# A change to a kernel

A Trainium2 kernel in raw Bass. Each change is traced through the code before it is run; then its result is given, and at the end why.

## The inputs

From the reference program:

~~~python
D_MODEL = 1024
BATCH = 1
SEQ = 512
DEPTH = 2
GRID_W = 64
CTX_LEN = 256
N_EVEN = (DEPTH + 1) // 2
N_ODD = DEPTH // 2
EPS = 1e-6
ROPE_BASE = 10000.0
RET_HEADS = 4
RET_DK = 128
RET_DV = 128
RET_CHUNK = 128
RET_QK = RET_HEADS * RET_DK
RET_VW = RET_HEADS * RET_DV
LRU_WIDTH = 512
LRU_BLOCKS = 8
LRU_BLOCK = LRU_WIDTH // LRU_BLOCKS
LRU_CONV = 4
LRU_C = 8.0
AB_SPLITS = (RET_QK, 2 * RET_QK, 2 * RET_QK + RET_VW, 2 * RET_QK + 2 * RET_VW,
             2 * RET_QK + 2 * RET_VW + LRU_WIDTH)
AB_IN = 2 * RET_QK + 2 * RET_VW + 2 * LRU_WIDTH
AB_MIX = RET_VW + LRU_WIDTH
MLA_HEADS = 16
MLA_NOPE = 64
MLA_ROPE = 32
MLA_V = 64
MLA_Q_RANK = 384
MLA_KV_RANK = 256
MLA_IN = MLA_Q_RANK + MLA_KV_RANK + MLA_ROPE
MLA_Q_BLOCK = 128
MLA_SCALE = (MLA_NOPE + MLA_ROPE) ** -0.5
MOE_GROUPS = 4
MOE_PER_GROUP = 8
MOE_EXPERTS = MOE_GROUPS * MOE_PER_GROUP
MOE_TOPK = 2
MOE_HIDDEN = 512
MOE_BLOCK = 128
kernel_name = 'hybrid_retention_rglru_mla_hmoe_dit'
~~~

The reference program's inputs, by name, type and shape:

~~~text
x: float32 [1, 512, 1024]
c: float32 [1, 1024]
ctx: float32 [1, 256, 1024]
c_ctx: float32 [1024]
ada_w: float32 [2, 1024, 6144]
ada_b: float32 [2, 6144]
norm_g: float32 [2, 2, 1024]
ab_w_in: float32 [1, 1024, 3072]
ab_w_out: float32 [1, 1024, 1024]
ret_decay_logit: float32 [1, 2, 4]
lru_conv_w: float32 [1, 4, 512]
lru_conv_b: float32 [1, 512]
lru_gate_w: float32 [1, 2, 2, 8, 64, 64]
lru_gate_b: float32 [1, 2, 2, 512]
lru_lambda: float32 [1, 2, 512]
mla_w_in: float32 [1, 1024, 672]
mla_q_norm_g: float32 [1, 384]
mla_kv_norm_g: float32 [1, 256]
mla_w_uq: float32 [1, 384, 1536]
mla_w_ukv: float32 [1, 256, 2048]
mla_w_out: float32 [1, 1024, 1024]
moe_group_w: float32 [2, 1024, 4]
moe_group_b: float32 [2, 4]
moe_expert_w: float32 [2, 1024, 32]
moe_expert_b: float32 [2, 32]
moe_w_gate: float32 [2, 32, 1024, 512]
moe_w_up: float32 [2, 32, 1024, 512]
moe_w_down: float32 [2, 32, 512, 1024]
final_norm_g: float32 [1024]
~~~

## The kernel

This version passes the check below. Parts that the changes do not touch are left out, as marked.

~~~python
import math
from contextlib import ExitStack
import numpy as np
import concourse.bass as bass
from concourse import mybir
F32 = mybir.dt.float32
I32 = mybir.dt.int32
ALU = mybir.AluOpType
ACT = mybir.ActivationFunctionType
AX = mybir.AxisListType.X
P = 128
DM = 1024
# ... lines 13 to 16 left out
KD = DM // P
# ... lines 18 to 33 left out
E = G * EPG
HID = 512
HT_N = HID // P
# ... lines 37 to 41 left out
    def __init__(self, eng, sem, base=0):
        self.eng, self.sem, self.n = eng, sem, base
# ... lines 44 to 62 left out
    def sem(self, name):
        self.sems.append(self.nc.alloc_semaphore(f"{self.tag}_{name}"))
        return self.sems[-1]
# ... lines 66 to 89 left out
def carve(space):
    used = [0]
    def piece(_name, shape):
        size = math.prod(shape[1:])
        part = space[:, used[0]:used[0] + size]
        used[0] += size
# ... lines 96 to 101 left out
class RowNorm:
# ... lines 103 to 111 left out
    def square(self, act, t):
        nc, col = self.nc, slice(t, t + 1)
# ... lines 114 to 121 left out
    def inverse(self, dve, link, t):
        col = slice(t, t + 1)
        dve.wait_ge(self.root_done, t + 1)
        refined_rsqrt(self.nc, link, self.rstd[:, col], self.root[:, col], self.ms[:, col], self.tmp[:, col])
class NormRoute(RowNorm):
    def __init__(self, nc, c, a, s, layer, sub, t0, x_half, h_out, h_stored, sb, logits, side, hT, ring):
        super().__init__(nc, c, a, s, t0, lambda eng, t: x_half(eng, 2 * t + 1), sb)
        self.layer, self.sub, self.h_out, self.h_stored, self.hT, self.ring = layer, sub, h_out, h_stored, hT, ring
        self.HB = len(h_stored)
        self.streams = range(1 if t0 else 2)
        S = len(self.streams)
# ... lines 133 to 139 left out
        self.cols = sb("ncols", [P, S, KD])
# ... lines 141 to 148 left out
    def columns(self, t):
        return slice(t % self.ring * P, (t % self.ring + 1) * P)
    def load(self, sp):
        a, layer = self.a, self.layer
        sp.dma_start(self.g[:], a["norm_g"][layer, self.sub:self.sub + 1, :]
                     .to_broadcast([P, DM])).then_inc(self.g_ready, 16)
        for st in self.streams:
            sp.dma_start(self.mb[:, st].rearrange("p r n -> p (r n)"),
                         self.c.mods[st, layer:layer + 1, self.sub * 3 * DM:(self.sub * 3 + 2) * DM]
                         .to_broadcast([P, 2 * DM])).then_inc(self.m_ready, 16)
        for st in self.streams:
            sp.dma_start(self.cols[:, st], self.c.mods[st, layer, self.sub * 3 * DM:(self.sub * 3 + 1) * DM]
                         .rearrange("(p k) -> p k", k=KD)).then_inc(self.cols_ready, 16)
        for part, name in ((slice(0, G), "moe_group"), (slice(G, ROUTES), "moe_expert")):
            n = part.stop - part.start
            sp.dma_start(self.rw[:, :, part], a[name + "_w"][layer].rearrange("(k p) n -> p k n", p=P)).then_inc(self.rw_ready, 16)
            sp.dma_start(self.rows_w[:, :, part], a[name + "_w"][layer].rearrange("(p k) n -> p k n", k=KD)).then_inc(self.cols_ready, 16)
            sp.dma_start(self.rb[:, part], a[name + "_b"][layer:layer + 1, :].to_broadcast([P, n])).then_inc(self.rw_ready, 16)
    def prepare(self, dve, link, eps=True):
        V = self.nc.vector
        S = len(self.streams)
# ... lines 170 to 177 left out
        for st in self.streams:
            product = self.hT[:, :, 0:ROUTES]
            link(V.tensor_tensor(product, self.rows_w[:], self.cols[:, st, :, None].to_broadcast([P, KD, ROUTES]), ALU.mult))
# ... lines 181 to 188 left out
        S = len(self.streams)
# ... lines 190 to 193 left out
    def scale(self, dve, t, half):
        cols = slice(half * 512, (half + 1) * 512)
# ... lines 196 to 199 left out
        self.nc.vector.tensor_tensor(self.h[:, t % self.HB, cols], self.c.X[:, self.t0 + t, cols],
                                     self.mb[:, self.stream(t), 1, cols], ALU.mult).then_inc(self.scaled, 1)
# ... lines 202 to 249 left out
        for half in range(2):
# ... lines 251 to 292 left out
def ab_project(nc, c, a, k, hT, rows, u, yT, space, gw, rest):
    with Scope(nc, "abp") as s:
        S = 2
# ... lines 296 to 310 left out
        R, I = ([RI[:, (2 * n + i) * TOK:(2 * n + i + 1) * TOK] for i in range(2)] for n in range(2))
# ... lines 312 to 326 left out
        ORDER = (2, 1, 4, 5, 3)
# ... lines 328 to 335 left out
        SR = len(sum_ring[0])
# ... lines 337 to 394 left out
        def ada_columns(r):
            l, part = divmod(r, PER)
            return l, slice(part * AC, (part + 1) * AC)
        def bias_rows(buf, st):
            return buf[st:P:32, :]
        def load_bias(eng, r, buf, ready):
            l, cols = ada_columns(r)
            for st in range(2):
                eng.dma_start(bias_rows(buf, st), a["ada_b"][l, cols].rearrange("(j n) -> j n", n=512)).then_inc(ready, 16)
        @block.sync
        def _(sp):
# ... lines 406 to 409 left out
            def ada_chunk(r, kk, buf, ready):
                l, cols = ada_columns(r)
                sp.dma_start(buf, a["ada_w"][l, :, cols].rearrange("(p k) n -> p k n", k=KD)[:, kk, :]).then_inc(ready, 16)
# ... lines 413 to 435 left out
            for dg in range(4):
                for half in range(2):
                    src = a["lru_gate_w"][0, dg // 2, dg % 2].rearrange("(c b) i j -> b i c j", b=2)
                    at = (half + dg % 2) % 2
                    sp.dma_start(gw[half * LB:(half + 1) * LB, dg // 2, :, at * LB:(at + 1) * LB],
                                 src[half]).then_inc(gw_ready, 16)
            sp.wait_ge(z_set, 1)
            cleared_to = 0
            for i in range(len(groups)):
# ... lines 445 to 466 left out
                if i in OUT_AT:
                    n = OUT_AT[i]
                    l, cols = ada_columns(ORDER[n])
                    sp.wait_ge(mod_done, n + 1)
                    for st in range(2):
                        sp.dma_start(c.mods[st, l, cols].rearrange("(j n) -> j n", n=512),
# ... lines 473 to 478 left out
        def _(pool):
# ... lines 480 to 502 left out
            for n, (b, lo) in enumerate((b, lo) for b in range(2) for lo in (0, L2)):
                pool.wait_ge(ev_act, C + (b + 1) * NT)
                xr = rows[:, b, CT + lo:CT + lo + L2, :].rearrange("p t (h two n) -> p t h two n", h=RH, two=2)
# ... lines 506 to 515 left out
        def _(pe):
            def ada_step(kk, buf):
                for j in range(4):
                    last = nc.tensor.matmul(aps[32 * j:32 * j + 32, :], sT[:, kk, :], buf[:, j * 512:(j + 1) * 512],
# ... lines 520 to 557 left out
            for i, (b, what) in enumerate(groups):
# ... lines 559 to 577 left out
                if i - C + 1 in BEFORE:
# ... lines 579 to 584 left out
                    for e, (o, m) in enumerate(PARTS):
                        for half in range(2):
                            ch = slice(half * LB, (half + 1) * LB)
# ... lines 588 to 670 left out
        def _(dve):
# ... lines 672 to 674 left out
            def ada_sum(n):
                r, kk = SUMMED[n // KD], n % KD
                buf = sum_ring[n >= KD][n % SR]
# ... lines 678 to 682 left out
                for st, total in enumerate(sums[r]):
                    s_col = sT[:, kk, st:st + 1]
                    if kk == 0:
                        last = V.tensor_scalar(total, buf, s_col, None, ALU.mult)
                    else:
                        last = V.scalar_tensor_tensor(out=total, in0=buf, scalar=s_col, in1=total, op0=ALU.mult, op1=ALU.add)
# ... lines 689 to 706 left out
            for n, lo in enumerate((0, NT // 2)):
                cols = slice(lo, lo + NT // 2)
                dve.wait_ge(root_done, n + 1)
                refined_rsqrt(nc, link, rstd[:, cols], root[:, cols], ms[:, cols], tmp[:, cols])
# ... lines 711 to 725 left out
            cols = mod_cols.rearrange("p n (j r) -> p r j n", r=32)
            V.tensor_copy(shift[:].rearrange("p s (j n) -> p s j n", j=2), cols[:, 0:2, 0:2, :]).then_inc(mod_ready, 1)
            for st in range(2):
                V.scalar_tensor_tensor(out=scale[:, st].rearrange("p (j n) -> p j n", j=2), in0=cols[:, st, 2:4, :], scalar=1.0,
# ... lines 730 to 800 left out
        s.sem(n) for n in ("ready", "io", "e_in", "e_out", "tchain", "lg_ready", "xi_done", "dm_done", "dcols"))
# ... lines 802 to 865 left out
def retention(nc, c, a, k, rows, qT, kT, w, w_ready, ms):
    ORDER = (list(range(NT)), list(range(CT))[::-1] + list(range(CT, NT))[::-1])
# ... lines 868 to 985 left out
def ab_output(nc, c, a, room, rows, yT, w, w_ready, ms, ew):
    with Scope(nc, "abo") as s:
        rT = rows[:, 2].rearrange("p t n -> p (t n)").rearrange("p (h n) -> p h n", h=RH)
        sg = rows[:, 3]
        used = carve(rows[:, 0:2].rearrange("p a t n -> p (a t n)"))
        tmp = [used(f"tmp{i}", [P, 512]) for i in range(2)]
# ... lines 992 to 1003 left out
        homes = {"njunk": used, "nh": used, "nmb": turned}
# ... lines 1005 to 1016 left out
        def _(sp):
            load_gates(sp, c, gate, gate_ready, 0, 0, 2)
            norm.load(sp)
# ... lines 1020 to 1095 left out
def add_gated(nc, dve, link, c, gate, t, half, t0, ps, tmp, mm, x_done):
    st = 1 if t0 + t < CT else 0
    n = 2 * t + half
    cols = slice(half * 512, (half + 1) * 512)
    dve.wait_ge(mm, n + 1)
    link(nc.vector.tensor_tensor(tmp[n % 2][:], ps[n % len(ps)][:], gate[:, st, cols], ALU.mult))
    nc.vector.tensor_tensor(c.X[:, t0 + t, cols], c.X[:, t0 + t, cols], tmp[n % 2][:], ALU.add).then_inc(x_done, 1)
    dve.wait_ge(x_done, n + 1)
def load_gates(sp, c, gate, ready, layer, sub, streams):
    for st in range(streams):
        sp.dma_start(gate[:, st], c.mods[st, layer:layer + 1, (sub * 3 + 2) * DM:(sub * 3 + 3) * DM]
                     .to_broadcast([P, DM])).then_inc(ready, 16)
PIECE = KD * HID
HOME_ROWS, HOME_W, HOME_Y = 4 * NT * QK, KD * DM, LT * TOK
def ab_layer(nc, c, a, k, home, room):
    with Scope(nc, "ab") as s:
# ... lines 1112 to 1124 left out
        pieces = [home[:, i * PIECE:(i + 1) * PIECE] for i in range(6)]
# ... lines 1126 to 1130 left out
def mla_inputs(nc, c, a, hT, k):
# ... lines 1132 to 1135 left out
    with Scope(nc, "mlain") as s:
# ... lines 1137 to 1164 left out
        def copy_out(eng_copy, eng_scale, i, kind, x, b):
            bank = ps[i % RB]
            if kind == "cq":
                return [eng_copy(p[:, x, :], bank[:, 0:QR])]
            if kind == "v":
                return [eng_copy(k.V[:, x, b * 512:(b + 1) * 512], bank[:])]
            if kind == "q":
                return [eng_copy(q[:, x, b * 512:(b + 1) * 512], bank[:])]
            if kind == "k":
# ... lines 1174 to 1207 left out
        def _(pe):
            wv = wkv[:].rearrange("p k (h two n) -> p k h two n", two=2, n=VD)
            def group(i):
                kind, x, b = groups[i]
# ... lines 1212 to 1214 left out
                if kind == "cq":
# ... lines 1216 to 1218 left out
                elif kind == "v":
# ... lines 1220 to 1222 left out
                elif kind == "q":
# ... lines 1224 to 1226 left out
                elif kind == "k":
# ... lines 1228 to 1285 left out
        def _(dve):
# ... lines 1287 to 1293 left out
            def inverse(n, lo, hi, width):
                cols = slice(lo, hi)
                dve.wait_ge(root_done, n)
                rms_rows(V, link, rstd[:, cols], root[:, cols], ms[:, cols], tmp[:, cols], width)
# ... lines 1298 to 1333 left out
def attention(nc, c, a, k):
# ... lines 1335 to 1342 left out
    with Scope(nc, "att") as s:
# ... lines 1344 to 1429 left out
        def _(dve):
# ... lines 1431 to 1437 left out
            def scale(n):
                i = slice(n % R, n % R + 1)
# ... lines 1440 to 1456 left out
def mla_output(nc, c, a, k, ew):
    L = NT - CT
    with Scope(nc, "mlao") as s:
# ... lines 1460 to 1472 left out
        def _(sp):
            norm.load(sp)
# ... lines 1475 to 1546 left out
def routing(nc, c, layer, t0, r, s, take, take_low, banks):
# ... lines 1548 to 1575 left out
        s.sem(n) for n in ("io_ready", "limit_set", "m_done", "pos_done", "rchain", "hots_done", "list_done", "counted", "listed"))
# ... lines 1577 to 1607 left out
    def vector(dve):
# ... lines 1609 to 1638 left out
            link(V.tensor_reduce(into, chosen.rearrange("p k (t e) -> p (k t) e", e=E), AX, ALU.add))
        of_expert(ioE, expert)
        dve.wait_ge(pos_done, 1)
        of_choice(pps.rearrange("p t e -> p (t e)")[:, None, :].to_broadcast([P, 2, T * E]), pos)
        link(V.tensor_reduce(cnt, cps.rearrange("p t e -> p e t"), AX, ALU.add))
        V.tensor_copy(r.cnt[:], cnt).then_inc(counted, 1)
        link(V.tensor_scalar(raw[:, 2 * T:], cnt, -1.0, 0.0, ALU.add, ALU.max))
        link(V.tensor_copy(whole[:], raw))
        link(V.tensor_scalar(shifted[:], whole[:], CAP.bit_length() - 1, None, ALU.arith_shift_right))
        link(V.tensor_copy(full, shifted[:]))
        link(V.tensor_tensor_scan(ends, onesE, blocks, 0.0, ALU.mult, ALU.add))
        link(V.tensor_tensor(starts, ends, blocks, ALU.subtract))
        link(V.scalar_tensor_tensor(out=starts, in0=starts, scalar=float(E - 1), in1=ioE,
                                    op0=ALU.add, op1=ALU.subtract))
        of_expert(starts, start)
        link(V.scalar_tensor_tensor(out=blk, in0=nb, scalar=0.0, in1=start, op0=ALU.is_gt, op1=ALU.mult))
        link(V.tensor_tensor(blk, blk, expert, ALU.add))
        link(V.tensor_tensor(blk, blk, nb, ALU.add))
        link(V.scalar_tensor_tensor(out=row, in0=nb, scalar=-float(CAP), in1=pos, op0=ALU.mult, op1=ALU.add))
        for k in range(2):
            half = slice(k * T, (k + 1) * T)
            link(V.tensor_tensor(blk_hot[:, half, :], iob[:, None, :].to_broadcast([P, T, NB]),
                                 blk[:, half, None].to_broadcast([P, T, NB]), ALU.is_equal))
            V.tensor_tensor(blk_hot[:, half, :], blk_hot[:, half, :], tokid[:, :, None].to_broadcast([P, T, NB]),
                            ALU.mult).then_inc(hots_done, 1)
            V.tensor_tensor(row_hot[:, half, :], iop[:, None, :].to_broadcast([P, T, P]),
                            row[:, half, None].to_broadcast([P, T, P]), ALU.is_equal).then_inc(hots_done, 1)
        link(V.scalar_tensor_tensor(out=r.slot[:, 0:2 * T], in0=blk, scalar=float(CAP), in1=row,
                                    op0=ALU.mult, op1=ALU.add))
        link(V.tensor_tensor(oute, ends[:, None, :].to_broadcast([P, OVB, E]),
                             iob[:, 0:OVB, None].to_broadcast([P, OVB, E]), ALU.is_le))
        link(V.tensor_reduce(ove[:, 0:OVB], oute, AX, ALU.add))
        link(V.tensor_scalar(ove[:, 0:OVB], ove[:, 0:OVB], float(E - 1), None, ALU.min))
        link(V.tensor_copy(ove[:, OVB:OVB + 1], ends[:, E - 1:E]))
        link(V.tensor_copy(r.more[:, 0:OVB + 1], ove))
        dve.wait_ge(list_done, 1)
        V.tensor_scalar(r.tok[:, 0:NB], lps, float(NONE), limit[:, 0:1], ALU.add, ALU.min).then_inc(listed, 1)
    return Routing(gpsimd, tensor, vector, counted, listed)
SLOTS = 3
class ExpertWeights:
    def __init__(self, nc, a, layer, early, freed=(), late=None, y_space=None):
        self.a, self.layer, self.early, self.freed, self.late, self.y_space = a, layer, early, freed, late, y_space
        self.scope = Scope(nc, f"moew{layer}").__enter__()
        self.buf = {}
        self.gu_ready = [self.scope.sem(f"gu_ready{i}") for i in range(SLOTS)]
        self.d_ready = [self.scope.sem(f"d_ready{i}") for i in range(SLOTS)]
        self.h_stored = [self.scope.sem(f"h_stored{i}") for i in range(2)]
        self.place(early)
        for kind, q, space in (*freed, *([late] if late else [])):
            self.buf[kind, q] = space.rearrange("p (k n) -> p k n", k=HT_N if kind == "d" else KD)
    def place(self, pieces):
        for kind, q in pieces:
            shape = [P, HT_N, DM] if kind == "d" else [P, KD, HID]
            self.buf[kind, q] = self.scope.sb(f"w{kind}{q}", shape, side="right")
    def place_rest(self):
# ... lines 1694 to 1709 stand in the diff
    def load_freed(self, sp):
        for kind, q, _space in self.freed:
            self.load(sp, kind, q, q)
    def rows_stored(self, eng, tiles):
        for stored in self.h_stored:
            eng.wait_ge(stored, 16 * (tiles // 2))
    def close(self):
        self.scope.__exit__(None, None, None)
class Further:
    def __init__(self, sync, gpsimd, tensor, scalar, vector):
        self.sync, self.gpsimd, self.tensor, self.scalar, self.vector = sync, gpsimd, tensor, scalar, vector
def further_blocks(nc, c, a, layer, t0, r, s, buf, before):
    T = NT - t0
    OVB = T * 2 - 1
    wg, wu, wd, idx, spare, xg, xT, sg, h, hT, y, xps, gps, ups, hps, yps = buf
    w_ready, idx_done, x_ready, xtr, xt, gu, sg_done, h_done, htr, ht, down, y_done, stored = (
        s.sem(n) for n in ("m_w_ready", "m_idx_done", "m_x_ready", "m_xtr", "m_xt", "m_gu", "m_sg_done", "m_h_done",
                           "m_htr", "m_ht", "m_down", "m_y_done", "m_stored"))
    wg_e = a["moe_w_gate"][layer].rearrange("e (k p) n -> e p k n", p=P)
    wu_e = a["moe_w_up"][layer].rearrange("e (k p) n -> e p k n", p=P)
    wd_e = a["moe_w_down"][layer].rearrange("e (k p) n -> e p k n", p=P)
    ys = c.ys.rearrange("(b p) n -> b p n", p=P)
    def asked(eng):
        return eng.value_load(r.more[0:1, OVB:OVB + 1], min_val=0, max_val=OVB)
    def sync(sp):
        num = asked(sp)
        with sp.If(num > 0):
            before.weights(sp)
            with sp.Fori(0, OVB) as b:
                with sp.If(b < num):
                    e = sp.value_load(r.more[0:1, bass.ds(b, 1)], min_val=0, max_val=E - 1)
                    sp.dma_start(wg[:], wg_e[bass.ds(e, 1)].rearrange("o p k n -> (o p) k n")).then_inc(w_ready, 16)
                    sp.dma_start(wu[:], wu_e[bass.ds(e, 1)].rearrange("o p k n -> (o p) k n")).then_inc(w_ready, 16)
                    sp.dma_start(wd[:], wd_e[bass.ds(e, 1)].rearrange("o p k n -> (o p) k n")).then_inc(w_ready, 16)
                    sp.wait_ge(y_done, b + 1)
                    sp.dma_start(ys[bass.ds(b + E, 1)].rearrange("o p n -> (o p) n"), y[:]).then_inc(stored, 16)
    def gpsimd(pool):
        num = asked(pool)
        with pool.If(num > 0):
            before.rows(pool)
            with pool.Fori(0, OVB) as b:
                with pool.If(b < num):
                    nc.gpsimd.tensor_copy(idx[:], r.tok[:, bass.ds(b + E, 1)]).then_inc(idx_done, 1)
                    pool.wait_ge(idx_done, b + 1)
                    nc.gpsimd.tensor_tensor(spare[:], spare[:], spare[:], ALU.add)
                    nc.gpsimd.indirect_dma_start(xg[:], None, c.h_rows[:, :],
                                                 bass.IndirectOffsetOnAxis(idx[:], 0), bounds_check=TOK - 1,
                                                 oob_is_err=False).then_inc(x_ready, 16)
                    pool.wait_ge(stored, b * 16 + 16)
    def tensor(pe):
        num = asked(pe)
        with pe.If(num > 0):
            with pe.Fori(0, OVB) as b:
                with pe.If(b < num):
# ... lines 1764 to 1775 left out
                    for k in range(HT_N):
# ... lines 1777 to 1779 left out
                    for half in range(2):
                        for k in range(HT_N):
                            last = nc.tensor.matmul(yps[half][:], hT[:, k, :],
                                                    wd[:, k, half * 512:(half + 1) * 512],
                                                    start=(k == 0), stop=(k == HT_N - 1))
# ... lines 1785 to 1798 left out
                    dve.wait_ge(xtr, b + 1)
                    nc.vector.tensor_copy(xT[:, 0:4, :], xps[0][:])
                    nc.vector.tensor_copy(xT[:, 4:8, :], xps[1][:]).then_inc(xt, 1)
                    dve.wait_ge(sg_done, b + 1)
                    nc.vector.tensor_tensor(h[:], sg[:], ups[:], ALU.mult).then_inc(h_done, 1)
                    dve.wait_ge(htr, b + 1)
                    nc.vector.tensor_copy(hT[:], hps[:]).then_inc(ht, 1)
                    dve.wait_ge(down, b + 1)
                    nc.vector.tensor_copy(y[:, 0:512], yps[0][:])
                    nc.vector.tensor_copy(y[:, 512:1024], yps[1][:]).then_inc(y_done, 1)
    return Further(sync, gpsimd, tensor, scalar, vector)
class Before:
    def __init__(self, weights, rows, stores):
        self.weights, self.rows, self.stores = weights, rows, stores
def experts(nc, c, a, layer, t0, r, w):
    with Scope(nc, f"exp{layer}") as s:
        S = len(w.g)
        LOOPS = (E - 1) // S
        H, Q = P // 2, P // 4
        HC = HID // 2
        idx = [s.sb(f"idx{i}", [P, 1], I32) for i in range(S)]
        y_space = s.sb("y", [P, S * DM]) if w.y_space is None else w.y_space
        y = [y_space[:, i * DM:(i + 1) * DM] for i in range(S)]
        spare = s.sb("spare", [1, 1])
        space = c.hT[:].rearrange("p k n -> p (k n)")
        xg = [space[:, i * DM:(i + 1) * DM] for i in range(S)]
        take = carve(space[:, S * DM:])
        xT = take("xT", [P, KD, P])
        sg = take("sg", [P, HID])
        h = take("h", [P, HID])
        hT = take("hT", [P, HT_N, P])
        x_by = [x.rearrange("r (p k) -> r k p", k=KD) for x in xg]
        h_by = h.rearrange("r (k p two) -> r k two p", p=P, two=2)
        xps = [s.ps(f"xps{i}", [P, 4, P]) for i in range(2)]
        gps, ups = s.ps("gps", [P, HID]), s.ps("ups", [P, HID])
        hps = s.ps("hps", [P, HT_N, P])
        yps = [s.ps(f"yps{i}", [P, 512]) for i in range(2)]
        route = routing(nc, c, layer, t0, r, s, carve(space[:, S * DM:]), carve(y_space[:]),
                        (gps, ups, hps[:].rearrange("p k n -> p (k n)"), yps[1][:]))
        x_ready = [s.sem(f"x_ready{i}") for i in range(S)]
        y_free = [s.sem(f"y_free{i}") for i in range(S)]
        (g_used, u_used, d_used, idx_done, xg_set, xg_free, xt_act, xt_dve, xtr, sg_done, h_done, htr, ht_done,
         y_act, y_dve) = (s.sem(n) for n in (
# ... lines 1842 to 1849 stand in the diff
        def all_stored(dve):
            dve.wait_ge(y_free[0], 16 * (len(range(0, E, S)) + 1))
        more = further_blocks(nc, c, a, layer, t0, r, s,
                              (w.g[0], w.u[0], w.d[0], idx[0], spare, xg[0], xT, sg, h, hT, y[0], xps, gps, ups, hps, yps),
                              Before(all_used, all_turned, all_stored))
        block = s.block()
        ys = c.ys.rearrange("(b p) n -> b p n", p=P)
        def turns(eng, turn):
            with eng.Fori(0, LOOPS) as i:
                for q in range(S):
                    turn(i * S + q, q, i)
            for n in range(LOOPS * S, E):
                turn(n, n % S, n // S)
        def rows_of(eng, n):
            return eng.value_load(r.cnt[0:1, bass.ds(n, 1)], min_val=0, max_val=TOK)
        def by_rows(eng, n, work):
            sized(eng, rows_of(eng, n), work)
        def staggered(eng, first, turn, last):
            rows = rows_of(eng, 0)
            first(rows)
            with eng.Fori(0, LOOPS) as i:
                before = rows_of(eng, i * S)
                for q in range(1, S + 1):
                    n = i * S + q
                    rows = rows_of(eng, n)
                    turn(n, q % S, i + q // S, (q - 1) % S, i + (q - 1) // S, rows, before)
                    before = rows
            before = rows_of(eng, LOOPS * S)
            for n in range(LOOPS * S + 1, E):
                rows = rows_of(eng, n)
                turn(n, n % S, n // S, (n - 1) % S, (n - 1) // S, rows, before, follow=n + 1 < E)
                before = rows
            last(E - 1, (E - 1) % S, (E - 1) // S, before)
        def sized(eng, rows, work):
            with eng.If(rows > H):
                work(P)
            with eng.Else():
                with eng.If(rows > Q):
                    work(H)
                with eng.Else():
                    work(Q)
        @block.sync
        def _(sp):
            if w.late:
                w.rows_stored(sp, NT - t0)
                w.load(sp, *w.late[0:2], S - 1)
            else:
                for kind, q in w.rest[:-1]:
                    w.load(sp, kind, q, q)
# ... lines 1899 to 1908 stand in the diff
            gate_up(0, 0)
            AHEAD = (E - S - 1) // S
            with sp.Fori(0, AHEAD) as i:
                for q in range(S):
                    gate_up(i * S + (q + 1), (q + 1) % S)
                    down(i * S + q, q)
            for n in range(AHEAD * S, E - S):
                if n + 1 < E - S:
                    gate_up(n + 1, (n + 1) % S)
                down(n, n % S)
            more.sync(sp)
        @block.gpsimd
        def _(pool):
            route.gpsimd(pool)
            nc.gpsimd.memset(spare[:], 0.0)
            for x in xg:
                nc.gpsimd.memset(x, 0.0).then_inc(xg_set, 1)
            pool.wait_ge(xg_set, S)
            w.rows_stored(pool, NT - t0)
            pool.wait_ge(route.counted, 1)
            def gather(n, q, index, listed=False):
                def work(rows):
                    if listed:
                        pool.wait_ge(route.listed, 1)
                    nc.gpsimd.indirect_dma_start(xg[q][0:rows, :], None, c.h_rows[:, :],
                                                 bass.IndirectOffsetOnAxis(index[0:rows], 0), bounds_check=TOK - 1,
                                                 oob_is_err=False).then_inc(x_ready[q], 16)
                by_rows(pool, n, work)
            def turn(n, q):
                pool.wait_ge(xg_free, n + 1)
                nc.gpsimd.tensor_copy(idx[q][:], r.tok[:, bass.ds(n + S, 1)]).then_inc(idx_done, 1)
                pool.wait_ge(idx_done, n + 1)
                nc.gpsimd.tensor_tensor(spare[:], spare[:], spare[:], ALU.add)
                gather(n + S, q, idx[q])
            for n in range(S):
                gather(n, n, r.tok[:, n:n + 1], listed=True)
            ROUNDS = (E - S) // S
            with pool.Fori(0, ROUNDS) as i:
                for q in range(S):
                    turn(i * S + q, q)
            for n in range(ROUNDS * S, E - S):
                turn(n, n % S)
            more.gpsimd(pool)
        @block.tensor
        def _(pe):
            route.tensor(pe)
            pe.wait_ge(route.listed, 1)
            def x_transposes(n, q, i):
                pe.wait_ge(x_ready[q], i * 16 + 16)
                pe.wait_ge(xt_act, n + 1)
                pe.wait_ge(xt_dve, n + 1)
                for k in range(KD):
                    last = nc.tensor.transpose(xps[k // 4][:, k % 4, :], x_by[q][:, k, :], c.ident[:])
# ... lines 1962 to 1968 stand in the diff
                def work(rows):
                    at = 0 if rows == P else H
                    if rows == Q:
                        for k in range(KD):
                            for j in range(2):
                                last_g = nc.tensor.matmul(gps[j * Q:(j + 1) * Q, 0:HC], x[:, k, 0:Q],
                                                          w.g[q][:, k, j * HC:(j + 1) * HC],
                                                          start=(k == 0), stop=(k == KD - 1))
                            for j in range(2):
# ... lines 1978 to 1999 stand in the diff
                pe.wait_ge(ht_done, n + 1)
                def work(rows):
                    at = 0 if rows == P else H
                    if rows == Q:
                        for k in range(2):
                            last = nc.tensor.transpose(hps[:, k, 0:H], h_by[H:P, 0, k, :], c.ident[H:P, H:P])
                    else:
                        for k in range(HT_N):
                            last = nc.tensor.transpose(hps[:, k, 0:rows], h_by[at:at + rows, k // 2, k % 2, :],
                                                       c.ident[at:at + rows, at:at + rows])
# ... lines 2010 to 2016 stand in the diff
                def work(rows):
# ... lines 2018 to 2023 stand in the diff
                                                        start=(k == 0), stop=(k == HT_N - 1))
# ... lines 2025 to 2030 stand in the diff
                                                start=(k == 0), stop=(k == HT_N - 1))
                    last.then_inc(d_used, 1)
                sized(pe, rows, work)
            def first(rows):
                up(0, 0, 0, rows)
                x_transposes(1, 1, 0)
                h_transposes(0, rows)
            def turn(n, q, i, qb, ib, rows, before, follow=True):
                up(n, q, i, rows)
                if follow:
                    x_transposes(n + 1, (q + 1) % S, i + (q + 1) // S)
                down(n - 1, qb, ib, before)
                h_transposes(n, rows)
            x_transposes(0, 0, 0)
            staggered(pe, first, turn, down)
            more.tensor(pe)
        @block.scalar
        def _(act):
            act.wait_ge(route.listed, 1)
            act.sem_inc(xt_act, 1)
            act.sem_inc(y_act, 1)
            for free in y_free:
                act.sem_inc(free, 16)
            def x_copy(n, q):
                act.wait_ge(xtr, n + 1)
                nc.scalar.copy(xT[:, 0:4, :], xps[0][:]).then_inc(xt_act, 1)
# ... lines 2057 to 2063 stand in the diff
                        return
                    nc.scalar.activation(sg[at:at + rows, :], gps[0:rows, :], ACT.Silu).then_inc(sg_done, 1)
                sized(act, rows, work)
            def rows_out(n, q, i, count):
                def store(rows):
                    act.wait_ge(y_act, n + 2)
                    act.wait_ge(y_dve, n + 2)
                    act.dma_start(ys[bass.ds(n, 1), 0:rows].rearrange("o p n -> (o p) n"), y[q][0:rows, :]).then_inc(y_free[q], 16)
                def work(rows):
                    act.wait_ge(d_used, n + 1)
                    act.wait_ge(y_free[q], i * 16 + 16)
                    if rows == Q:
                        nc.scalar.copy(y[q][0:Q, 0:HC], yps[0][0:Q, 0:HC])
                        nc.scalar.copy(y[q][0:Q, HC:2 * HC], yps[0][Q:2 * Q, 0:HC]).then_inc(y_act, 1)
                    else:
                        nc.scalar.copy(y[q][0:rows, 0:512], yps[0][0:rows, :]).then_inc(y_act, 1)
                    fewer = {P: H + Q, H: Q + Q // 2, Q: Q // 2}[rows]
                    with act.If(count > fewer):
                        store(rows)
                    with act.Else():
                        store(fewer)
                sized(act, count, work)
            def first(rows):
                silu(0, rows)
                x_copy(1, 1)
            def turn(n, q, i, qb, ib, rows, before, follow=True):
                silu(n, rows)
                if follow:
                    x_copy(n + 1, (q + 1) % S)
                rows_out(n - 1, qb, ib, before)
            x_copy(0, 0)
            staggered(act, first, turn, rows_out)
            more.scalar(act)
            for q in range(S):
                act.wait_ge(y_free[q], 16 * (len(range(q, E, S)) + 1))
        @block.vector
        def _(dve):
            route.vector(dve)
            dve.wait_ge(route.listed, 1)
            dve.sem_inc(xt_dve, 1)
            dve.sem_inc(h_done, 1)
            dve.sem_inc(ht_done, 1)
            dve.sem_inc(y_dve, 1)
            def x_copy(n, q):
                dve.wait_ge(xtr, n + 1)
                dve.sem_inc(xg_free, 1)
                nc.vector.tensor_copy(xT[:, 4:8, :], xps[1][:]).then_inc(xt_dve, 1)
# ... lines 2111 to 2117 stand in the diff
                        return
                    nc.vector.tensor_tensor(h[at:at + rows, :], sg[at:at + rows, :], ups[at:at + rows, :],
                                            ALU.mult).then_inc(h_done, 1)
                sized(dve, rows, work)
            def turned(n, rows):
                def work(rows):
                    dve.wait_ge(htr, n + 1)
                    if rows == Q:
                        nc.vector.tensor_copy(hT.rearrange("p (a b) r -> p b a r", b=2)[:, :, :, 0:Q],
                                              hps[:, 0:2, 0:H].rearrange("p b (a r) -> p b a r", a=2)).then_inc(ht_done, 1)
                    else:
                        nc.vector.tensor_copy(hT[:, :, 0:rows], hps[:, :, 0:rows]).then_inc(ht_done, 1)
                sized(dve, rows, work)
            def rows_out(n, q, i, rows):
                def work(rows):
                    at = 0 if rows == P else H
                    dve.wait_ge(d_used, n + 1)
                    dve.wait_ge(y_free[q], i * 16 + 16)
                    if rows == Q:
                        nc.vector.tensor_copy(y[q][0:Q, 2 * HC:3 * HC], yps[1][H:H + Q, 0:HC])
                        nc.vector.tensor_copy(y[q][0:Q, 3 * HC:4 * HC], yps[1][H + Q:P, 0:HC]).then_inc(y_dve, 1)
                        return
                    nc.vector.tensor_copy(y[q][0:rows, 512:1024], yps[1][at:at + rows, :]).then_inc(y_dve, 1)
                sized(dve, rows, work)
            def first(rows):
                hidden(0, rows)
                x_copy(1, 1)
                turned(0, rows)
            def turn(n, q, i, qb, ib, rows, before, follow=True):
                hidden(n, rows)
                if follow:
                    x_copy(n + 1, (q + 1) % S)
                rows_out(n - 1, qb, ib, before)
                turned(n, rows)
            x_copy(0, 0)
            staggered(dve, first, turn, rows_out)
            more.vector(dve)
def combine(nc, c, a, layer, t0, r, prefetch=None):
    T = NT - t0
    with Scope(nc, f"comb{layer}") as s:
        YB = 3
        y = [[s.sb(f"y{b}{k}", [P, DM]) for k in range(2)] for b in range(YB)]
        got = [s.sem(f"got{b}") for b in range(YB)]
# ... lines 2161 to 2169 left out
        def _(sp):
            load_gates(sp, c, gate, gate_ready, layer, 1, 1 if t0 else 2)
            sp.wait_ge(got[0], 32)
            norm.load(sp)
# ... lines 2174 to 2177 left out
        def _(pool):
            for t in range(T + 1):
                if t < T:
                    if t >= YB:
                        pool.wait_ge(x_done, t - YB + 1)
                    for k in range(2):
                        nc.gpsimd.indirect_dma_start(y[t % YB][k][:], None, c.ys[:, :],
                                                     bass.IndirectOffsetOnAxis(r.slot[:, k * T + t:k * T + t + 1], 0)
# ... lines 2186 to 2232 left out
def combine_into_mla(nc, c, a, r, m):
    T = NT
    layer = 0
    with Scope(nc, f"comb{layer}") as s:
# ... lines 2237 to 2243 left out
        cols = s.sb("cols", [P, 5, KD])
# ... lines 2245 to 2255 left out
        def _(sp):
# ... lines 2257 to 2260 left out
            load_gates(sp, c, gate, gate_ready, layer, 1, 2)
# ... lines 2262 to 2264 left out
        def _(pool):
            link = Chain(pool, pchain)
            def turned(t):
                col = slice(t, t + 1)
# ... lines 2269 to 2278 left out
            for t in range(T):
                if t >= YB:
                    pool.wait_ge(x_done, t - YB + 1)
                for k in range(2):
                    nc.gpsimd.indirect_dma_start(y[t % YB][k][:], None, c.ys[:, :],
                                                 bass.IndirectOffsetOnAxis(r.slot[:, k * T + t:k * T + t + 1], 0)
# ... lines 2285 to 2290 left out
        def _(act):
# ... lines 2292 to 2297 left out
            def evict(t):
                st = 1 if t < CT else 0
                act.wait_ge(tr, 2 * t + 1)
                for kk in range(4):
                    last = nc.scalar.activation(c.hT[:, kk, t * P:(t + 1) * P], tp[2 * (t % 2)][:, kk, :], ACT.Identity,
                                                scale=cols[:, 2 * st + 1, kk:kk + 1], bias=cols[:, 2 * st, kk:kk + 1])
# ... lines 2304 to 2326 left out
        def _(dve):
# ... lines 2328 to 2330 left out
            def inverse(t):
                col = slice(t, t + 1)
                dve.wait_ge(norm.root_done, t + 1)
                V.reciprocal(norm.rstd[:, col], norm.root[:, col]).then_inc(inverted, 1)
            def evict(t):
                st = 1 if t < CT else 0
                dve.wait_ge(tr, 2 * t + 2)
                for kk in range(4, KD):
                    last = V.tensor_scalar(c.hT[:, kk, t * P:(t + 1) * P], tp[2 * (t % 2) + 1][:, kk - 4, :],
                                           cols[:, 2 * st + 1, kk:kk + 1], cols[:, 2 * st, kk:kk + 1], ALU.mult, ALU.add)
# ... lines 2341 to 2347 left out
            link(V.tensor_copy(cols[:], cps[:]))
            for st in range(2):
                V.scalar_tensor_tensor(out=cols[:, 2 * st + 1, :], in0=cols[:, 2 * st + 1, :], scalar=1.0, in1=cols[:, 4, :],
# ... lines 2351 to 2407 left out
def moe_rows(nc, c, a, layer, t0, r, w):
    w.place_rest()
    experts(nc, c, a, layer, t0, r, w)
# ... lines 2411 to 2413 left out
class FinalNorm(RowNorm):
# ... lines 2415 to 2418 left out
    def load(self, sp):
        sp.dma_start(self.g[:], self.a["final_norm_g"].rearrange("(o n) -> o n", o=1)
                     .to_broadcast([P, DM])).then_inc(self.g_ready, 16)
# ... lines 2422 to 2439 left out
def backbone(nc, a, out):
    c = Box()
    c.out = out
    c.mods = nc.dram_tensor("mods", (2, DEPTH, 6 * DM), F32, kind="Internal").ap()
    c.h_rows = nc.dram_tensor("h_rows", (TOK, DM), F32, kind="Internal").ap()
    slots = (E + 2 * NT - 1) * P
    c.ys = nc.dram_tensor("ys", (slots, DM), F32, kind="Internal").ap()
    with Scope(nc, "all") as s:
# ... lines 2448 to 2450 left out
        c.ident, c.ones, c.before = (s.sb(n, [P, P]) for n in ("ident", "ones", "before"))
# ... lines 2452 to 2454 left out
        with Scope(nc, "home") as s0:
            home = s0.sb("pieces", [P, 6 * PIECE])[:]
            room = s0.sb("room", [P, SLOTS * DM])[:]
            with Scope(nc, "tables") as s1:
                k = Box()
                k.sp = s1.sb("sp", [P, 2 * RH + 2 * LT])
# ... lines 2461 to 2474 left out
_INS = ['x', 'c', 'ctx', 'c_ctx', 'ada_w', 'ada_b', 'norm_g', 'ab_w_in', 'ab_w_out', 'ret_decay_logit',
        'lru_conv_w', 'lru_conv_b', 'lru_gate_w', 'lru_gate_b', 'lru_lambda', 'mla_w_in', 'mla_q_norm_g',
        'mla_kv_norm_g', 'mla_w_uq', 'mla_w_ukv', 'mla_w_out', 'moe_group_w', 'moe_group_b', 'moe_expert_w',
        'moe_expert_b', 'moe_w_gate', 'moe_w_up', 'moe_w_down', 'final_norm_g']
# ... lines 2479 to 2491 left out
def kernel(**inputs):
# ... lines 2493 to 2496 left out
    for name in _INS:
        v = np.ascontiguousarray(inputs[name])
        arrays[f"in_{name}"] = v
        args[name] = nc.dram_tensor(f"in_{name}", v.shape, mybir.dt.from_np(v.dtype), kind="ExternalInput").ap()
    for name, v in rope_tables().items():
        arrays[f"in_{name}"] = v
        args[name] = nc.dram_tensor(f"in_{name}", v.shape, F32, kind="ExternalInput").ap()
    out = nc.dram_tensor("out", (1, SEQ, DM), F32, kind="ExternalOutput").ap()
    backbone(nc, args, out)
    return run(nc, [arrays], core_ids=[0]).results[0]["out"]
~~~

## The check

Each version is built for the chip and then run in the instruction-level simulator with its race detector on. The run must end, and the outputs must be finite and agree with the reference within bounds. A version can fail by a data race, a semaphore race, a deadlock, NaN or inf, wrong values, a read of memory that it has not written, or a refusal by the build. The simulator fills memory that was never written with NaN and refuses most reads of bytes that still belong to an earlier tile.

## Change 1, to the kernel above

~~~diff
--- before.py
+++ after.py
@@ -1694,16 +1694,20 @@
         self.rest = [(kind, q) for q in range(SLOTS) for kind in "gud" if (kind, q) not in self.buf]
         self.place(self.rest)
         self.g, self.u, self.d = ([self.buf[kind, q] for q in range(SLOTS)] for kind in "gud")
-    def load(self, sp, kind, e, q):
+    def load_half(self, sp, kind, e, q, half):
         if kind == "d":
-            src = self.a["moe_w_down"][self.layer].rearrange("e (k p two) n -> e p k (two n)", p=P, two=2)[bass.ds(e, 1)]
-            sp.dma_start(self.buf[kind, q][:].rearrange("p (k two) n -> p k (two n)", two=2),
+            src = self.a["moe_w_down"][self.layer].rearrange("e (k p two) n -> e p k (two n)", p=P, two=2)[bass.ds(e, 1), :, half:half + 1]
+            sp.dma_start(self.buf[kind, q][:].rearrange("p (k two) n -> p k (two n)", two=2)[:, half:half + 1],
                          src.rearrange("o p k n -> (o p) k n")).then_inc(self.d_ready[q], 16)
             return
         name = "moe_w_gate" if kind == "g" else "moe_w_up"
-        src = self.a[name][self.layer].rearrange("e (p k) n -> e p (k n)", p=P)[bass.ds(e, 1)]
-        sp.dma_start(self.buf[kind, q][:].rearrange("p k n -> p (k n)"),
+        cols = slice(half * PIECE // 2, (half + 1) * PIECE // 2)
+        src = self.a[name][self.layer].rearrange("e (p k) n -> e p (k n)", p=P)[bass.ds(e, 1), :, cols]
+        sp.dma_start(self.buf[kind, q][:].rearrange("p k n -> p (k n)")[:, cols],
                      src.rearrange("o p m -> (o p) m")).then_inc(self.gu_ready[q], 16)
+    def load(self, sp, kind, e, q):
+        for half in range(2):
+            self.load_half(sp, kind, e, q, half)
     def load_early(self, sp):
         for kind, q in self.early:
             self.load(sp, kind, q, q)
@@ -1842,8 +1846,8 @@
              "g_used", "u_used", "d_used", "idx_done", "xg_set", "xg_free", "xt_act", "xt_dve", "xtr", "sg_done",
              "h_done", "htr", "ht_done", "y_act", "y_dve"))
         def all_used(sp):
-            sp.wait_ge(g_used, E)
-            sp.wait_ge(u_used, E)
+            sp.wait_ge(g_used, 2 * E)
+            sp.wait_ge(u_used, 2 * E)
             sp.wait_ge(d_used, E)
         def all_turned(pool):
             pool.wait_ge(xtr, E)
@@ -1899,10 +1903,10 @@
                 sp.wait_ge(x_ready[0], 16)
                 w.load(sp, *w.rest[-1], S - 1)
             def gate_up(n, q):
-                sp.wait_ge(g_used, n + 1)
-                w.load(sp, "g", n + S, q)
-                sp.wait_ge(u_used, n + 1)
-                w.load(sp, "u", n + S, q)
+                for kind, used in (("g", g_used), ("u", u_used)):
+                    for half in range(2):
+                        sp.wait_ge(used, n * 2 + half + 1)
+                        w.load_half(sp, kind, n + S, q, half)
             def down(n, q):
                 sp.wait_ge(d_used, n + 1)
                 w.load(sp, "d", n + S, q)
@@ -1962,7 +1966,7 @@
                 last.then_inc(xtr, 1)
             def up(n, q, i, rows):
                 x = xT
-                pe.wait_ge(w.gu_ready[q], i * 32 + 32)
+                pe.wait_ge(w.gu_ready[q], i * 64 + 64)
                 pe.wait_ge(xt_act, n + 2)
                 pe.wait_ge(xt_dve, n + 2)
                 pe.wait_ge(h_done, n + 1)
@@ -1978,22 +1982,25 @@
                                 last_u = nc.tensor.matmul(ups[H + j * Q:H + (j + 1) * Q, 0:HC], x[:, k, 0:Q],
                                                           w.u[q][:, k, j * HC:(j + 1) * HC],
                                                           start=(k == 0), stop=(k == KD - 1))
-                        last_g.then_inc(g_used, 1)
-                        last_u.then_inc(u_used, 1)
+                            if k % (KD // 2) == KD // 2 - 1:
+                                last_g.then_inc(g_used, 1)
+                                last_u.then_inc(u_used, 1)
                         return
                     if rows == P:
                         for bank, wt, used in ((gps, w.g[q], g_used), (ups, w.u[q], u_used)):
                             for k in range(KD):
                                 last = nc.tensor.matmul(bank[:], x[:, k, :], wt[:, k, :], start=(k == 0), stop=(k == KD - 1))
-                            last.then_inc(used, 1)
+                                if k % (KD // 2) == KD // 2 - 1:
+                                    last.then_inc(used, 1)
                         return
                     for k in range(KD):
                         last_g = nc.tensor.matmul(gps[0:rows, :], x[:, k, 0:rows], w.g[q][:, k, :],
                                                   start=(k == 0), stop=(k == KD - 1))
                         last_u = nc.tensor.matmul(ups[at:at + rows, :], x[:, k, 0:rows], w.u[q][:, k, :],
                                                   start=(k == 0), stop=(k == KD - 1))
-                    last_g.then_inc(g_used, 1)
-                    last_u.then_inc(u_used, 1)
+                        if k % (KD // 2) == KD // 2 - 1:
+                            last_g.then_inc(g_used, 1)
+                            last_u.then_inc(u_used, 1)
                 sized(pe, rows, work)
             def h_transposes(n, rows):
                 pe.wait_ge(h_done, n + 2)
@@ -2010,7 +2017,7 @@
                     last.then_inc(htr, 1)
                 sized(pe, rows, work)
             def down(n, q, i, rows):
-                pe.wait_ge(w.d_ready[q], i * 16 + 16)
+                pe.wait_ge(w.d_ready[q], i * 32 + 16)
                 pe.wait_ge(ht_done, n + 2)
                 pe.wait_ge(y_act, n + 1)
                 pe.wait_ge(y_dve, n + 1)
@@ -2018,6 +2025,8 @@
                     at = 0 if rows == P else H
                     if rows == Q:
                         for k in range(HT_N):
+                            if k == HT_N // 2:
+                                pe.wait_ge(w.d_ready[q], i * 32 + 32)
                             for j in range(4):
                                 last = nc.tensor.matmul(yps[j // 2][j * Q:(j + 1) * Q, 0:HC], hT[:, k, 0:Q],
                                                         w.d[q][:, k, j * HC:(j + 1) * HC],
@@ -2025,6 +2034,8 @@
                         last.then_inc(d_used, 1)
                         return
                     for k in range(HT_N):
+                        if k == HT_N // 2:
+                            pe.wait_ge(w.d_ready[q], i * 32 + 32)
                         nc.tensor.matmul(yps[0][0:rows, :], hT[:, k, 0:rows], w.d[q][:, k, 0:512],
                                          start=(k == 0), stop=(k == HT_N - 1))
                         last = nc.tensor.matmul(yps[1][at:at + rows, :], hT[:, k, 0:rows], w.d[q][:, k, 512:1024],
@@ -2057,7 +2068,7 @@
             def silu(n, rows):
                 def work(rows):
                     at = 0 if rows == P else H
-                    act.wait_ge(g_used, n + 1)
+                    act.wait_ge(g_used, n * 2 + 2)
                     act.wait_ge(h_done, n + 1)
                     if rows == Q:
                         nc.scalar.activation(sg[H:P, 0:HC], gps[0:H, 0:HC], ACT.Silu).then_inc(sg_done, 1)
@@ -2111,7 +2122,7 @@
             def hidden(n, rows):
                 def work(rows):
                     at = 0 if rows == P else H
-                    dve.wait_ge(u_used, n + 1)
+                    dve.wait_ge(u_used, n * 2 + 2)
                     dve.wait_ge(sg_done, n + 1)
                     if rows == Q:
                         nc.vector.tensor_tensor(h[H:P, 0:HC], sg[H:P, 0:HC], ups[H:P, 0:HC], ALU.mult).then_inc(h_done, 1)
~~~

### Trace

1. The hunks in order.
- `load` is split into `load_half`: each weight buffer is filled by two DMAs, each adding 16 to `gu_ready[q]` or `d_ready[q]`.
- `all_used`: the waits on `g_used` and `u_used` go from E to 2E.
- `gate_up` on SP: each half reload waits `used >= 2n + half + 1`.
- `up` on PE: the `gu_ready` wait becomes `i*64 + 64`.
- `up`, three branches: `g_used` and `u_used` are incremented at k = 3 and k = 7.
- `down` on PE: first wait `d_ready[q] >= i*32 + 16`, and a second wait `i*32 + 32` before k = 2 in both branches.
- `silu` on ACT waits `g_used >= 2n + 2`; `hidden` on DVE waits `u_used >= 2n + 2`.
- No new buffer, bank or semaphore. Constants: KD = 8, HID = 512, HT_N = 4, PIECE = 4096, E = 32, S = 3.

2. Slices of g and u. Are the halves the ranges that PE releases? `cols = slice(half * PIECE // 2, (half + 1) * PIECE // 2)` parses as (half*4096)//2, giving 0:2048 and 2048:4096. In the view `p (k n)` with n = 512, half 0 is k = 0..3 and half 1 is k = 4..7. The source `e (p k) n -> e p (k n)` is cut at the same columns. Both halves together cover the old transfer.

3. Slices of d. The buffer is [P, 4, 1024]. The view `p (k two) n -> p k (two n)` has k of size 2, so `[:, half:half + 1]` covers buffer rows 0,1 for half 0 and rows 2,3 for half 1. The source `e p k (two n)` has 512 = 2·128·2 rows and is sliced on the same k; after `o p k n -> (o p) k n` it is [128, 1, 2048], as is the destination. PE reads `w.d[q][:, k, ...]` for k = 0,1 from half 0 and k = 2,3 from half 1, and `HT_N // 2` = 2 sits on that boundary. Shapes agree.

4. `g_used` and `u_used` counts. `k % 4 == 3` holds at k = 3 and k = 7, so each expert adds 2 to each in all three branches. Only PE increments them. The Trainium skill, page TensorE: Matmul & The Clock Gate, states that matmuls start and end in program order, so the value 2n+1 means that expert n's matmuls up to k = 3 are complete. In the Q branch `last_g` is the j = 1 matmul of that k, and j = 0 precedes it.

5. The early reload of g and u. Can SP overwrite bytes that PE still reads? For n = 0, SP waits `g_used >= 1` and writes columns 0:2048 of slot 0 while PE reads k = 4..7, columns 2048:4096. These are disjoint. It then waits 2 and writes the second half. For n = 10 the waits are 21 and 22; for the last, n = 28, they are 57 and 58, below the total of 64. `all_used` waits 64, which is reached exactly. `sp.wait_ge(used, n * 2 + half + 1)` closes this.

6. `silu` and `hidden`. For n = 0 they wait 2, the k = 7 matmul that ends the accumulation; for n = 31 they wait 64. PSUM `gps` and `ups` are therefore read only after their groups finish, and the intermediate value 2n+1 releases neither engine.

7. `gu_ready[q]`. One round of a slot is four DMAs, 64 in all, and PE waits `i*64 + 64`: 64 for n = 0, 256 for n = 10 (q = 1, i = 3), 704 for n = 31 (q = 1, i = 10, eleven rounds). Can a later round fill the count? The first DMA of round i+1 waits `g_used >= 2n+1`, which PE posts only after passing this wait. So only the full four transfers meet the value. Early and freed loads go through `load` and also give two DMAs per buffer.

8. `d_ready[q]`, the issuing side. The SP function `down` is `sp.wait_ge(d_used, n + 1)` followed by `w.load(sp, "d", n + S, q)`. `load` is now `for half in range(2): self.load_half(...)`, with no wait between the two calls. Both DMAs end in `.then_inc(self.d_ready[q], 16)`. Two transfers are thus in flight together on one semaphore. The first-round loads in `load_early`, `load_freed` and the head of the sync block have the same form.

9. `d_ready[q]`, the waiting side. PE has `pe.wait_ge(w.d_ready[q], i * 32 + 16)` and then runs k = 0,1, which read half 0. For expert 0 the value is 16; for expert 3 (q = 0, i = 1) it is 48; for expert 31 it is 336. Each is 16 above the finished rounds, while the pair in flight adds 32. Does that value imply that half 0 has landed? The Trainium skill, page DMA: Bandwidth & Descriptors, states that each of the 16 engines posts its own +1, that completion is not first-in first-out per issuing engine, and that with two DMAs on one semaphore the later one's early completions can fill the count. With 128 partitions each half runs on 16 engines. Eight engines finishing both halves give 16 while eight others have not finished half 0. At whole-transfer grain, half 1 finishing first also gives 16.

10. Does another wait close it? The other waits in PE's `down` are `ht_done >= n+2`, `y_act >= n+1` and `y_dve >= n+1`, which concern hT and the `yps` banks. The `gu_ready` wait counts different transfers. For expert 3, SP issues the d pair after `d_used >= 1`, and PE's `up(3)` depends on g and u DMAs issued before that pair. No printed line orders half 0 before half 1 or before PE's k = 0 matmul. The wait at `i*32 + 16` can be met by different increments.

11. The second wait, `i*32 + 32`, needs both halves. The next round's DMAs wait `d_used >= n+1`, posted on the last matmul after this wait, so it is unambiguous. It sits inside `work`, once per taken branch, and protects k = 2,3 only.

12. Progress. SP in `gate_up(n+1)` waits on PE's `up(n+1)`, whose weights were issued by `gate_up(n-2)`; `down(n)` waits on PE's `down(n)`, whose weights came from `down(n-3)`. Every wait value is reachable, so no cycle forms. The tensor part of `further_blocks` uses its own `w_ready`; parts of it are left out.

13. Weighing. Slices, `g_used`, `u_used` and `gu_ready` counts all close. The one fault is the half-count wait on `d_ready[q]`, present for every expert from `down(0)` of layer 0. An unordered read of half 0 follows from it, but the ambiguous wait is met first and is the cause. The forecast is a semaphore race at `pe.wait_ge(w.d_ready[q], i * 32 + 16)`, with a report as a data race on `w.d[q]` the second possibility.

Verdict before the run: it fails with a semaphore race (chance of passing: 10 in 100).

### Result

The version failed with a semaphore race.

~~~text
SemaphoreRace: PE (I-3786) waits for semaphore $105 moew0_d_ready0 >= 48, which can be met by SP (I-2998) (incremented it to 48) and also by SP (I-3003) (incremented it to 64): on hardware the wait may pass after either.
~~~

## Trying a fix

Step 9 found this fault: the 48 on `moew0_d_ready0` is its value for expert 3, and I-2998 and I-3003 are the two half loads of step 8. Each half needs its own semaphore per slot, which keeps the early start on half 0.

~~~diff
--- before.py
+++ after.py
@@ -1682,5 +1682,5 @@
         self.buf = {}
         self.gu_ready = [self.scope.sem(f"gu_ready{i}") for i in range(SLOTS)]
-        self.d_ready = [self.scope.sem(f"d_ready{i}") for i in range(SLOTS)]
+        self.d_ready = [self.scope.sem(f"d_ready{i}") for i in range(2 * SLOTS)]
         self.h_stored = [self.scope.sem(f"h_stored{i}") for i in range(2)]
         self.place(early)
@@ -1699,5 +1699,5 @@
             src = self.a["moe_w_down"][self.layer].rearrange("e (k p two) n -> e p k (two n)", p=P, two=2)[bass.ds(e, 1), :, half:half + 1]
             sp.dma_start(self.buf[kind, q][:].rearrange("p (k two) n -> p k (two n)", two=2)[:, half:half + 1],
-                         src.rearrange("o p k n -> (o p) k n")).then_inc(self.d_ready[q], 16)
+                         src.rearrange("o p k n -> (o p) k n")).then_inc(self.d_ready[2 * q + half], 16)
             return
         name = "moe_w_gate" if kind == "g" else "moe_w_up"
@@ -2018,5 +2018,5 @@
                 sized(pe, rows, work)
             def down(n, q, i, rows):
-                pe.wait_ge(w.d_ready[q], i * 32 + 16)
+                pe.wait_ge(w.d_ready[2 * q], i * 16 + 16)
                 pe.wait_ge(ht_done, n + 2)
                 pe.wait_ge(y_act, n + 1)
@@ -2027,5 +2027,5 @@
                         for k in range(HT_N):
                             if k == HT_N // 2:
-                                pe.wait_ge(w.d_ready[q], i * 32 + 32)
+                                pe.wait_ge(w.d_ready[2 * q + 1], i * 16 + 16)
                             for j in range(4):
                                 last = nc.tensor.matmul(yps[j // 2][j * Q:(j + 1) * Q, 0:HC], hT[:, k, 0:Q],
@@ -2036,5 +2036,5 @@
                     for k in range(HT_N):
                         if k == HT_N // 2:
-                            pe.wait_ge(w.d_ready[q], i * 32 + 32)
+                            pe.wait_ge(w.d_ready[2 * q + 1], i * 16 + 16)
                         nc.tensor.matmul(yps[0][0:rows, :], hT[:, k, 0:rows], w.d[q][:, k, 0:512],
                                          start=(k == 0), stop=(k == HT_N - 1))
~~~

Each d semaphore now gets one DMA per round, and the next is issued only after `d_used`, which PE posts after both waits. So `i * 16 + 16` has one meaning, and each wait covers exactly the rows read after it. Three more semaphores per layer are needed; the number $105 suggests room under 256. A left-out user of `d_ready` or a fault hidden in the `g_used` and `gu_ready` halves is the remaining risk, and a small one. Chance of passing: 88 in 100.

The patched version passed the check.

The run confirms the separate semaphores and that three more per layer fit; the version was not run on a chip. The patch cures the fault: each wait now needs one whole transfer. It gives up no overlap, since PE still starts on half 0 before half 1 has landed. The printed lines show no other place to mend. That no left-out line uses `d_ready` in the old form was a guess, which the pass supports.

## Why change 1 failed

The rule comes from the Trainium skill, page DMA: Bandwidth & Descriptors: each of 16 engines posts its own +1, so with two DMAs in flight on one semaphore a partial count does not say which bytes have landed. A chip could thus multiply stale weights (not run). Before the change each round was one DMA on `d_ready[q]`, awaited in full, and the next load waited on `d_used`.

The trace in hindsight. Step 9 decided it; the counts of steps 2 to 7 hold.

Step 9's "half 1 finishing first also gives 16" fits the message but not the page it cites: an engine's increment lands only after its earlier writes, so with both halves on all 16 engines a finished half 1 implies half 0 landed. The eight-engine mix is the real route.

Step 13's "from `down(0)` of layer 0" rested on left-out lines: the report is at 48, so the waits at 16 for experts 0 to 2 drew none. The result settles the doubt about a data race report, and the patched version passed with the `g_used`, `u_used` and `gu_ready` counts unchanged.

To carry over. When one DMA is split into parts and a consumer starts on the first part, check that each wait value can be reached only by the complete transfer it needs. Parts in flight together on one semaphore, where no other wait orders them before the consumer, are safe only under a wait for their full sum.
